# A change to a kernel

A Trainium2 kernel in raw Bass. Each change is traced through the code before it is run; then its result is given, and at the end why.

## The inputs

From the reference program:

~~~python
D_MODEL = 1024
BATCH = 1
SEQ = 512
DEPTH = 1
HEAD_DIM = 64
FOX_HEADS = 8
SB_HEADS = 4
POOL_GROUPS = 4
POOL_WINDOWS = (2, 4, 8, 16)
POOL_GROUP_DIM = 64
FOX_W = FOX_HEADS * HEAD_DIM
SB_W = SB_HEADS * HEAD_DIM
POOL_W = POOL_GROUPS * POOL_GROUP_DIM
D_MIX = FOX_W + POOL_W + SB_W
Q_BLOCK = 128
EPS = 1e-6
NEG = -1e30
IN_SPLITS = (
    FOX_W, FOX_W, FOX_W, FOX_W,
    FOX_HEADS,
    POOL_W, POOL_W,
    SB_W, SB_W, SB_W, SB_W,
)
D_IN = sum(IN_SPLITS)
DEPTH_2 = 2
N_A_LAYERS = DEPTH_2 // 2
N_B_LAYERS = DEPTH_2 - N_A_LAYERS
M_HEADS = 4
M_DV = D_MODEL // M_HEADS
M_DK = M_DV // 2
M_CHUNK = 64
GATE_CAP = 15.0
M_QK_W = M_HEADS * M_DK
M_V_W = M_HEADS * M_DV
M_IN_COLS = 2 * M_QK_W + 2 * M_V_W + 2 * M_HEADS
M_SPLITS = [M_QK_W, 2 * M_QK_W, 2 * M_QK_W + M_V_W, 2 * M_QK_W + 2 * M_V_W, 2 * M_QK_W + 2 * M_V_W + M_HEADS]
A_HEAD_DIM = 64
A_Q_HEADS = D_MODEL // A_HEAD_DIM
A_KV_HEADS = 4
A_GROUP = A_Q_HEADS // A_KV_HEADS
WINDOW = 128
PLE_DIM = 256
def setup_inputs(seed=0):
    out = dict(first_inputs(seed))
    for name, value in second_inputs(seed + 1).items():
        if name != "x":
            out[name + "_2"] = value
    return out
def setup_inputs(seed=0):
    import zlib
    import numpy as np
    out = dict(_drawn_inputs(seed))
    spreads = {}
    factors = {'norm_g': 4.388,
     'q_norm_g': 31.036,
     'k_norm_g': 26.308,
     'pool_scale': 22.882,
     'a_b_igate_2': 200.0,
     'a_head_norm_g_2': 200.0,
     'kv_b_2': 8.0,
     'b_b_q_2': 47.857,
     'b_sinks_2': 8.0,
     'b_b_o_2': 4.247,
     'ple_b_gate_2': 8.0,
     'a_b_fgate_2': 8.0}
    for name, (base, spread) in spreads.items():
        noise = np.random.default_rng([zlib.crc32(name.encode()), seed]).standard_normal(out[name].shape)
        drawn = base * np.exp(spread * noise) if base else spread * noise
        out[name] = __import__('jax').numpy.asarray(drawn.astype(out[name].dtype))
    for name, factor in factors.items():
        out[name] = (out[name] * factor).astype(out[name].dtype)
    return out
~~~

## The kernel

This version passes the check below. Parts that the changes do not touch are left out, as marked.

~~~python
from contextlib import ExitStack
import numpy as np
import concourse.bass as bass
from concourse import mybir
F32 = mybir.dt.float32
F32R = mybir.dt.float32r
I32 = mybir.dt.int32
BF16 = mybir.dt.bfloat16
ACT = mybir.ActivationFunctionType
ALU = mybir.AluOpType
P = 128
T = 512
NT = T // P
D = 1024
KD = D // P
D_FF = 4 * D
HALF_FF = D_FF // 2 // P
HD = 64
FOX_HEADS, SB_HEADS, POOL_GROUPS = 8, 4, 4
M_HEADS, M_DK, M_DV = 4, 128, 256
Q_HEADS = 16
POOL_WINDOWS = (2, 4, 8, 16)
PAD = POOL_WINDOWS[-1]
ROPE_DIM, ROPE_THETA = 16, 500000.0
ROPE_APART = 32
ALPHA = float((2 * 2) ** 0.25)
EPS, LN_EPS, CAP = 1e-6, 1e-5, 15.0
QK_SCALE = HD ** -0.5
NEG = -1e30
RAW_SLOTS, W_SLOTS = 2, 4
X_PARTS = 4
# ... lines 32 to 45 stand in the diff
PHASES += [(n.format(0), t, b, e) for n, t, b, e in _MLP]
PHASES += [("rope3", 10, 1, "act"), ("v3", 2, 1, "dve"), ("out3", 8, 1, "dve")]
PHASES += [(n.format(1), t, b, e) for n, t, b, e in _MLP]
class Phase:
    def __init__(self, first, tiles, per_tile, act_before, dve_before, reader):
        self.first, self.tiles, self.per_tile, self.reader = first, tiles, per_tile, reader
        self.blocks = int(tiles * per_tile)
        self.last = first + self.blocks
        self.act_before, self.dve_before = act_before, dve_before
        self.before = act_before if reader == "act" else dve_before
        self.bank_read = {}
def plan():
    out, block, act, dve, held = {}, 0, 0, 0, {}
    for name, tiles, per_tile, reader in PHASES:
        ph = out[name] = Phase(block, tiles, per_tile, act, dve, reader)
        ph.bank_read = dict(held)
# ... lines 62 to 68 left out
PLAN, N_BLOCKS = plan()
def constant_columns():
# ... lines 71 to 81 left out
    count = np.minimum(np.arange(PAD)[None, None, :] + 1.0, window[:, :, None])
# ... lines 83 to 95 left out
    at, cols = {}, []
    for name, a in parts.items():
        a = np.asarray(a, np.float32)
        at[name] = (sum(x.shape[1] for x in cols), a.shape[1])
# ... lines 100 to 128 left out
def build(nc, x, weights, constants, params, positions, ple_in, out):
    with ExitStack() as ctx:
        def sb(name, shape, dt=F32, where=None):
            if where is None:
                return ctx.enter_context(nc.sbuf_tensor(name, shape, dt, side="right"))
            return where.enter_context(nc.sbuf_tensor(name, shape, dt, side="left"))
        def sem(name):
            return ctx.enter_context(nc.semaphore(name))
        X = sb("X", [P, KD, T])
        A_hi = sb("A_hi", [P, KD, T], F32R, ctx)
        A_lo = sb("A_lo", [P, KD, T], F32R, ctx)
        W_raw = sb("W_raw", [P, RAW_SLOTS, KD * P])
        W_hi = sb("W_hi", [P, W_SLOTS, KD * P], F32R, ctx)
        W_lo = sb("W_lo", [P, W_SLOTS, KD * P], F32R, ctx)
        CONST = sb("CONST", [P, CONSTANTS.shape[1]])
        PARAM = sb("PARAM", [P, N_PARAMS])
        SUM, SQSUM = sb("SUM", [P, T]), sb("SQSUM", [P, T])
        SQ = sb("SQ", [P, 2, T])
# ... lines 147 to 149 left out
        SMALL = sb("SMALL", [P, 64])
# ... lines 151 to 153 left out
        HOLD, HOLD_ACT = sb("HOLD", [1, 1 + W_SLOTS]), sb("HOLD_ACT", [1, 20])
# ... lines 155 to 157 left out
        HEAD_MEAN_R = sb("HEAD_MEAN_R", [P, P], F32R)
        with ExitStack() as part:
            QK = sb("QK", [P, 8, T], F32, part)
            SBQ, SBK = sb("SBQ", [P, 2, T], F32, part), sb("SBK", [P, 2, T], F32, part)
            PX = sb("PX", [P, 2, PAD + T], F32, part)
            with ExitStack() as sub:
                SQ_hi, SQ_lo = sb("SQ_hi", [P, 2, T], F32R, sub), sb("SQ_lo", [P, 2, T], F32R, sub)
            V1 = sb("V1", [P, NT, 6, P], F32, part)
            with ExitStack() as sub:
                R_hi, R_lo = sb("R_hi", [P, KD, T], F32R, sub), sb("R_lo", [P, KD, T], F32R, sub)
                RSTD = sb("RSTD", [P, T], F32, sub)
            G1 = sb("G1", [P, 8, T], F32, part)
            WIN, POOLED = sb("WIN", [P, 2, PAD + T], F32, part), MIX
            with ExitStack() as sub:
# ... lines 172 to 177 stand in the diff
                MINUS_R = sb("MINUS_R", [P, 2, P], F32R, sub)
            with ExitStack() as sub:
                ATT = sb("ATT", [P, 2, PACKED], F32, sub)
            with ExitStack() as sub:
                SP_lo = sb("SP_lo", [P, 2, PACKED], F32R, sub)
# ... lines 183 to 186 left out
        with ExitStack() as part:
# ... lines 188 to 193 left out
            DEC = sb("DEC", [P, M_HEADS, PACKED], F32, part)
# ... lines 195 to 220 left out
        PS = ctx.enter_context(nc.psum_tensor("PS", [P, 8, T], F32))
        def const(name, width=None, row=slice(None), skip=0):
            at, full = CONST_AT[name]
            return CONST[row, at + skip:at + skip + (width or full)]
        def param(name, i=0, rows=slice(None)):
            at = PARAM_AT[name][0]
            return PARAM[rows, at + i:at + i + 1]
# ... lines 228 to 232 left out
        w_hi, w_lo = sem("w_hi"), sem("w_lo")
        raw_hi, raw_lo = sem("raw_hi"), sem("raw_lo")
        block_done = sem("block_done")
        sums_read = {"act": sem("sums_read_act"), "dve": sem("sums_read_dve")}
        by_act, by_dve = sums_read["act"], sums_read["dve"]
        a_hi, a_lo = sem("a_hi"), sem("a_lo")
# ... lines 239 to 242 left out
        var_ready, sd_ready = sem("var_ready"), sem("sd_ready")
        rstd_cols, rstd_ready = sem("rstd_cols"), sem("rstd_ready")
# ... lines 245 to 254 stand in the diff
        mix_ready = sem("mix_ready")
        gated = sem("gated")
# ... lines 257 to 259 left out
        qk_sq, qk_lo, qk_ms, qk_sd, qk_normed = (sem("qk_" + n) for n in ("sq", "lo", "ms", "sd", "normed"))
# ... lines 261 to 266 left out
        m_tanh, m_capped, m_soft, m_log_f, m_shifted, m_rows, m_cols_turned, m_cols = (
            sem("m_" + n) for n in ("tanh", "capped", "soft", "log_f", "shifted", "rows", "cols_turned", "cols"))
        m_spread, m_dec, m_scored, m_w, m_weighed, m_var, m_sd, m_normed, m_turned = (
            sem("m_" + n) for n in ("spread", "dec", "scored", "w", "weighed", "var", "sd", "normed", "turned"))
# ... lines 271 to 301 left out
        O_BANK, SPREAD_BANK = 1, 0
# ... lines 303 to 328 left out
        def packed(buffer, slot, j=None, skip=0, width=None):
# ... lines 330 to 365 left out
        A_STAGE = {n: i for i, n in enumerate(["norm", "mixed1", "x1", "mixed2", "ln0", "ln1", "ple0", "mixed3",
                                               "ln2", "ln3"])}
# ... lines 368 to 415 left out
        def _(pe):
            def product(phase, hi, lo, ready, ready_at, beside=None, woven=False,
# ... lines 418 to 471 left out
                def tile(i, j):
# ... lines 473 to 486 left out
                    for b in range(per):
                        slot = (ph.first + j * per + b) % W_SLOTS
                        pe.wait_ge(w_lo, i * per + (ph.first + b + 1))
                        for count, k in enumerate(order):
# ... lines 491 to 495 left out
                            first, last = at == 0, at == per * KD - 1
                            pe.matmul(PS[:, bank, :], W_hi[:, slot, w], hi[:, kk, :], start=first, stop=False)
                            pe.matmul(PS[:, bank, :], W_lo[:, slot, w], hi[:, kk, :], start=False, stop=False)
                            done = pe.matmul(PS[:, bank, :], W_hi[:, slot, w], lo[:, kk, :], start=False, stop=last)
# ... lines 500 to 507 left out
            def value_product(phase, finished):
                ph, banks = PLAN[phase], VALUE_BANKS[phase]
                def multiply(b, t, k):
                    slot, tokens = (ph.first + b) % W_SLOTS, slice(t * P, t * P + P)
                    w = slice(k % 2 * T, k % 2 * T + T)
                    if k == 0 and banks[t] in ph.bank_read:
                        reader, count = ph.bank_read[banks[t]]
                        pe.wait_ge(sums_read[reader], count)
                    out = PS[:, banks[t], :]
                    pe.matmul(out, A_hi[:, k, tokens], W_hi[:, slot, w], start=k == 0, stop=False)
                    pe.matmul(out, A_hi[:, k, tokens], W_lo[:, slot, w], start=False, stop=False)
                    return pe.matmul(out, A_lo[:, k, tokens], W_hi[:, slot, w], start=False, stop=k == KD - 1)
                for b in range(ph.tiles - 1):
                    pe.wait_ge(w_lo, ph.first + b + 1)
                    for k in (2 * b, 2 * b + 1):
                        for t in range(NT):
                            done = multiply(b, t, k)
                    done.then_inc(block_done, 1)
                b = ph.tiles - 1
                pe.wait_ge(w_lo, ph.first + b + 1)
                for t in range(NT):
# ... lines 529 to 534 stand in the diff
                    slot, tokens = (ph.first + b) % W_SLOTS, slice(t * P, t * P + P)
                    w = slice(k % 4 * 2 * P, (k % 4 + 1) * 2 * P)
                    out = PS[:, banks[t // 2], t % 2 * 2 * P:(t % 2 + 1) * 2 * P]
                    first, last = k == 0 and t % 2 == 0, k == KD - 1
                    pe.matmul(out, B_hi[:, k, tokens], W_hi[:, slot, w], start=first, stop=False, skip_group_check=True)
                    pe.matmul(out, B_hi[:, k, tokens], W_lo[:, slot, w], start=False, stop=False, skip_group_check=True)
                    return pe.matmul(out, B_lo[:, k, tokens], W_hi[:, slot, w], start=False, stop=last,
                                     skip_group_check=True)
                pe.wait_ge(w_lo, ph.first + 1)
                for t in range(NT):
                    for k in range(4):
                        done = multiply(0, t, k)
                done.then_inc(block_done, 1)
                between()
                pe.wait_ge(w_lo, ph.first + 2)
                for t in range(NT):
                    for k in range(4, KD):
                        done = multiply(1, t, k)
# ... lines 553 to 626 left out
            def head_norm(i):
                if i == 0:
                    pe.wait_ge(head_mean_in, 1)
                pe.wait_ge(qk_lo, i + 1)
                if i >= 2:
                    pe.wait_ge(qk_normed, i - 1)
                bank = PS[:, beside_bank(i), :]
                pe.matmul(bank, HEAD_MEAN_R[:], SQ_hi[:, i % 2, :], start=True, stop=False)
                pe.matmul(bank, HEAD_MEAN_R[:], SQ_lo[:, i % 2, :], start=False, stop=True).then_inc(qk_ms, 1)
# ... lines 636 to 774 left out
            def late_tile(i, bank, tiles=range(KD)):
                ph = PLAN["late1"]
                slot = (ph.first + i) % W_SLOTS
                pe.wait_ge(w_lo, ph.first + i + 1)
                for k in tiles:
                    w = slice(k * P, k * P + P)
                    pe.matmul(PS[:, bank, :], W_hi[:, slot, w], A_hi[:, k, :], start=k == 0, stop=False)
                    pe.matmul(PS[:, bank, :], W_lo[:, slot, w], A_hi[:, k, :], start=False, stop=False)
# ... lines 783 to 793 stand in the diff
                        pe.wait_ge(mix_ready, KD + FOX_HEADS // 2)
                    for j in range(NT):
                        if c == 0 and j == 2:
                            pe.wait_ge(by_act, late + 2)
# ... lines 798 to 806 left out
                def sums(h):
                    def add(part, j):
                        moving = packed(part, h % 2, j)
                        mm = pe.matmul(packed_scores(h, j), MINUS_R[:, 0, :], moving, start=False, stop=True,
                                       skip_group_check=True)
                        for i in range(j):
                            mm = pe.matmul(packed_scores(h, i, (j - i) * P), MINUS_R[:, 1, :], moving, start=False,
                                           stop=True, skip_group_check=True)
                        return mm
                    pe.wait_ge(sb_sp_hi, h + 1)
                    for j in (1, 2, 3, 0):
                        add(SP_hi, j)
                    pe.wait_ge(sb_sp_lo, h + 1)
                    for j in (1, 2):
                        add(SP_lo, j)
                    add(SP_lo, 3).then_inc(sb_summed, 1)
                    add(SP_lo, 0).then_inc(sb_summed, 1)
                def weigh(c):
                    pe.wait_ge(sb_att_later, 2 * c + 2)
                    for j in (1, 2, 3, 0):
                        if j == 0:
                            pe.wait_ge(sb_att, 2 * c + 2)
                        for h in (2 * c, 2 * c + 1):
                            half = slice(h % 2 * HD, h % 2 * HD + HD)
                            mm = pe.matmul(PS[half, 6 + c, j * P:T], V1[:, j, 4 + c, half], packed(ATT, h % 2, j),
# ... lines 832 to 844 stand in the diff
                pe.wait_ge(by_act, late + 4)
                pool_product(0)
# ... lines 847 to 854 left out
                pe.wait_ge(by_act, late + 6)
# ... lines 856 to 936 left out
            def from_a(phase, stage, beside=None, woven=False, between=None, by_halves=False, apart=False, order=range(KD)):
                product(phase, A_hi, A_lo, a_lo, KD * A_STAGE[stage], beside=beside, woven=woven,
                        between=between, by_halves=by_halves, apart=apart, order=order)
            def from_embedded(phase, beside=None, woven=False):
                product(phase, B_hi, B_lo, a_lo, KD * A_STAGE["ple0"], beside=beside, woven=woven)
            def project(l, half, i, k):
                ph = PLAN[f"proj{l}" + half]
                slot, bank = ph.first % W_SLOTS, PROJECTION_BANKS[i]
                if k == 0:
                    if i == 0:
                        pe.wait_ge(p_lo, l + 1)
                        pe.wait_ge(w_lo, ph.first + 1)
                    if bank in ph.bank_read:
                        reader, count = ph.bank_read[bank]
                        pe.wait_ge(sums_read[reader], count)
# ... lines 952 to 955 left out
                if k == 1:
                    mm.then_inc(block_done if i == ph.tiles - 1 else proj_part, 1)
            def mlp(l):
                for half, letter in enumerate("ab"):
                    from_a(f"up{l}{letter}", f"ln{2 * l}", woven=half == 0)
                    product(f"down{l}{letter}", H_hi, H_lo, h_lo, HALF_FF * (2 * l + half))
                layer_stats(2 * l + 1)
# ... lines 963 to 969 stand in the diff
            pe.wait_ge(qk_normed, 8)
            pe.wait_ge(by_act, PLAN["v1"].before)
            forgetting_attention()
            stick_breaking()
            from_a("out1", "mixed1", order=OUT1_ORDER)
# ... lines 975 to 1001 left out
        def _(act):
            own = Own(act, act_own)
            held, tables = [0], [8]
            def sums(phase, step):
                ph = PLAN[phase]
                def tile(i, j):
                    act.wait_ge(block_done, (i + 1) * int(ph.per_tile) + ph.first)
                    step(i, PS[:, j % ACC, :], ph.before + i)
                grouped(act, ph.tiles, tile, ACC)
# ... lines 1011 to 1030 left out
            def first_norm():
# ... lines 1032 to 1034 left out
                for k in range(KD):
                    if k % (KD // X_PARTS) == 0:
                        act.wait_ge(x_in[k // (KD // X_PARTS)], 16)
                    act.activation(R_hi[:, k, :], X[:, k, :], ACT.Identity, scale=param("norm_g", k)).then_inc(raw_hi, 1)
                act.dma_start(CONST[:, FIRST_CONSTANTS:], constants[:, FIRST_CONSTANTS:]).then_inc(c_rest, 16)
                for k in range(KD):
                    if k >= 3:
                        act.wait_ge(sq_added, k - 2)
                    act.activation(SQ[:, k % 2, :] if k else PS[:, 7, :], X[:, k, :], ACT.Square).then_inc(sq_ready, 1)
                act.wait_ge(p_in, 16)
                act.wait_ge(stats_done, 1)
# ... lines 1046 to 1055 stand in the diff
                if i >= 2:
                    act.wait_ge(qk_normed, i - 1)
                act.activation(MIX[:, i % 2, :], PS[:, 4 + i % 2, :], ACT.Sqrt, bias=EPS_COL[:, 0:1]).then_inc(qk_sd, 1)
            def head_squares(i):
                act.wait_ge(by_dve, i + 1)
                if i >= 2:
# ... lines 1062 to 1074 stand in the diff
                    for n in (i + 2, i + 3):
                        if n < 8:
# ... lines 1077 to 1089 stand in the diff
                    if t < NT - 1:
                        act.wait_ge(finished, t + 1)
                    else:
                        act.wait_ge(block_done, ph.last)
                    groups = dst(t).shape[1]
                    act.activation(dst(t), PS[:, VALUE_BANKS[phase][t], :].rearrange("p (g c) -> p g c", g=groups),
                                   ACT.Copy).then_inc(by_act, 1)
            def into(dst, func, bias=None):
                def step(i, bank, at):
                    b = {} if bias is None else {"bias": param(bias, i)}
                    act.activation(dst(i), bank, func, **b).then_inc(by_act, 1)
# ... lines 1101 to 1109 left out
            def forgetting_attention():
                def exponent(g, h):
                    act.wait_ge(FOX.maxed, g + 1)
                    if g:
                        act.wait_ge(FOX.turned, 2 * g + h - 1)
                    for first, i, width in fox_blocks(g):
                        at = FOX.column(i, h)
                        last = act.activation(PR[:, h, first:first + width], PS[:, score_bank(g, h), first:first + width],
                                              ACT.Exp, bias=SMALL[:, at:at + 1],
                                              accum_out=sum_columns(g // 3)[:, at:at + 1])
                    last.then_inc(FOX.exped, 1)
                def copy(g):
                    width = fox_width(g)
                    act.wait_ge(FOX.turned, 2 * g + 1)
                    if g >= 2:
                        act.wait_ge(FOX.weighed, g - 1)
                    act.activation(PT[:, 2 * (g % 2), 0:width], PS[:, 6, 0:width], ACT.Copy).then_inc(FOX.read_by_act, 1)
                for g in range(FOX.steps):
# ... lines 1128 to 1134 stand in the diff
                widen(FOX, FOX.pairs - 1)
            def window_attention():
                def mixed(p):
                    act.wait_ge(mix_ready, 3 * KD + p + 1)
                    act.activation(A_hi[:, p, :], MIX[:, 0, :], ACT.Copy).then_inc(a_hi, 1)
                def exponent(v, h):
# ... lines 1141 to 1143 left out
                    if v >= 4:
                        act.wait_ge(SWA.turned, v - 3)
# ... lines 1146 to 1174 left out
            def stick_breaking():
# ... lines 1176 to 1181 left out
                def softplus_pair(c):
# ... lines 1183 to 1191 left out
                    for h in (2 * c, 2 * c + 1):
                        z = packed(ATT, h % 2)
                        act.activation(z, z, ACT.Ln, bias=1.0).then_inc(sb_soft, 1)
                def softplus_hi(h):
                    act.wait_ge(sb_sp1, h + 1)
                    act.activation(packed(SP_hi, h % 2), packed(ATT, h % 2), ACT.Copy).then_inc(sb_sp_hi, 1)
                def late_gate_in(at, i, gates):
                    ph = PLAN["late1"]
                    act.wait_ge(block_done, ph.first + at + i + 1)
                    act.activation(G1[:, gates + i, :], PS[:, (6, 7)[(i + at // 4) % 2], :], ACT.Copy).then_inc(by_act, 1)
# ... lines 1202 to 1208 stand in the diff
                softplus_hi(1)
                late_gate_in(2, 1, 6)
                load_table(ACT.Exp)
# ... lines 1212 to 1226 left out
                    split(mixed1(k), k, 1, mix_ready, KD + k + 1)
                split(mixed1(6), 6, 1, mix_ready, KD + 5)
# ... lines 1229 to 1239 stand in the diff
                act.wait_ge(by_act, PLAN["qk2"].act_before + 1)
                act.activation(MG[:, 1, :], MG[:, 0, :], ACT.Tanh, scale=1.0 / CAP).then_inc(m_tanh, 1)
                act.wait_ge(m_capped, 1)
                fg = slice(32, 32 + M_HEADS)
                log_one_plus_exp(MG[fg, 0, :], MG[fg, 2, :]).then_inc(m_soft, 1)
                act.wait_ge(m_log_f, 1)
                act.activation(ROWS[:, 3, :], MG[fg, 1, :], ACT.Copy).then_inc(m_shifted, 1)
            def memory_columns():
# ... lines 1248 to 1250 left out
                act.activation(MCOL[:, :, 1, :], cols[:, :, 1, :], ACT.Exp, scale=-2.0).then_inc(m_cols, 1)
                act.wait_ge(m_cols, 1)
            def decays(heads):
                for h in heads:
                    act.wait_ge(m_spread, h + 1)
                    plain = spread_bank(h)
                    for j in range(NT):
# ... lines 1258 to 1260 left out
                        last = act.activation(packed(DEC, h, j, 0, P), PS[:, plain + 1, j * P:j * P + P], ACT.Exp, bias=u)
                    last.then_inc(m_dec, 1)
            def matrix_memory():
                load_table(ACT.Sqrt)
                def normed(h, half):
# ... lines 1266 to 1269 left out
                    for i in (2 * half, 2 * half + 1):
                        act.activation(H2F[:, h, i, :], memory_out(h, i), ACT.Identity,
                                       scale=SMALL[:, 12 + 4 * h + i:13 + 4 * h + i],
                                       bias=SMALL[:, 48 + i:49 + i]).then_inc(m_normed, 1)
# ... lines 1274 to 1299 left out
            def layer_norm(n, g, b, stage):
# ... lines 1301 to 1313 left out
                for k in range(KD):
# ... lines 1315 to 1318 left out
                    if k == 3:
                        act.activation(X[:, 0, :], X[:, 0, :], ACT.Identity, scale=param(g, 0),
                                       bias=param(b, 0)).then_inc(x_home, 1)
# ... lines 1322 to 1342 left out
            def embed(l):
# ... lines 1344 to 1358 left out
                for i in range(KD - 1):
                    act.wait_ge(block_done, ph.first + i + 1)
# ... lines 1361 to 1363 left out
                act.wait_ge(block_done, ph.last)
                gate(KD - 1, PS[:, HALF_BANKS[1], HALVES[1]], None)
            def rope(i, bank, at):
                if i >= 2:
                    act.wait_ge(roped, i - 1)
                for to in range(0, P, ROPE_APART):
                    rows, swapped = slice(to, to + ROPE_APART), slice(to ^ ROPE_APART, (to ^ ROPE_APART) + ROPE_APART)
                    last = act.activation(PS[rows, 4 + i % 2, :], bank[swapped], ACT.Identity,
                                          bias=param("b_rope", i, swapped))
                last.then_inc(rope_swapped, 1)
                act.activation(RAWQ[:, i % 2, :], bank, ACT.Identity, bias=param("b_rope", i)).then_inc(by_act, 1)
# ... lines 1375 to 1381 stand in the diff
                act.wait_ge(rows_zeroed, 1)
                act.wait_ge(fox_rows, 3)
# ... lines 1384 to 1394 left out
            act.wait_ge(by_dve, PLAN["out1"].before + 1)
            act.activation(X1_hi[:], X[:, 0, :], ACT.Copy).then_inc(x1_hi, 1)
# ... lines 1397 to 1432 left out
        def _(dve):
# ... lines 1434 to 1484 left out
            def first_norm():
# ... lines 1486 to 1488 left out
                    dve.scalar_tensor_tensor(out=R_lo[:, k, :], in0=X[:, k, :], scalar=param("norm_g", k),
                                             in1=R_hi[:, k, :].bitcast(F32), op0=ALU.mult,
                                             op1=ALU.subtract).then_inc(raw_lo, 1)
# ... lines 1492 to 1502 left out
                for k in range(KD):
# ... lines 1504 to 1506 left out
                    dve.scalar_tensor_tensor(out=MIX[:, k % 2, :], in0=X[:, k, :], scalar=param("norm_g", k), in1=PS[:, 6, :],
                                             op0=ALU.mult, op1=ALU.mult).then_inc(mix_ready, 1)
                    if k:
# ... lines 1510 to 1515 stand in the diff
            def running_sum(out, rows_in):
                n = out.shape[0]
                return dve.tensor_tensor_scan(out, MEAN[0:n, :], rows_in, 0.0, ALU.mult, ALU.add)
            def fox_gates():
# ... lines 1520 to 1528 left out
                for part in range(3):
                    dve.tensor_copy(FF_PART[:, part, :], FF[:, 0, :]).then_inc(fox_rows, 1)
# ... lines 1531 to 1538 left out
            def fox_qk():
                for i in range(2):
                    head_low(i)
                for i in range(8):
# ... lines 1543 to 1546 left out
                    g = GK[:, 0:1] if i < 4 else param("k_norm_g")
                    dve.scalar_tensor_tensor(out=QK[:, i, :], in0=QK[:, i, :], scalar=g, in1=inverse, op0=ALU.mult,
                                             op1=ALU.mult).then_inc(qk_normed, 1)
# ... lines 1550 to 1560 stand in the diff
                bias = PARAM[:, at:at + 2 * P].unsqueeze(1).broadcast_to([P, 2, 2 * P])
                if g == 0:
                    dve.wait_ge(v3_summed, 1)
                else:
                    dve.wait_ge(block_done, ph.last)
# ... lines 1566 to 1568 left out
            def forgetting_attention():
                def maxima(g):
# ... lines 1571 to 1573 left out
                    for n, (at, i, width) in enumerate(blocks):
                        last = dve.tensor_reduce(SMALL[:, raw_at + 2 * n:raw_at + 2 * n + 2],
# ... lines 1576 to 1614 left out
            def window_attention():
# ... lines 1616 to 1657 left out
                for g in range(2 * SWA.pairs):
# ... lines 1659 to 1669 left out
                    if c == 0 and p >= 2:
                        low_part(p - 2, stage_at, MIX[:, 0, :])
                copy(SWA.steps - 1)
                inverse(SWA.pairs - 1)
                low_part(SWA.pairs - 2, stage_at, MIX[:, 0, :])
# ... lines 1675 to 1682 stand in the diff
                for s in range(steps):
                    rows = slice(HD, P) if s == steps - 1 else slice(0, P)
                    own.wait()
                    own(dve.tensor_tensor(WIN[rows, dst, PAD:], src[rows, PAD:], src[rows, PAD - 2 ** s:PAD + T - 2 ** s],
# ... lines 1687 to 1950 left out
            def copy_constants():
                dve.wait_ge(c_rest, 16)
                dve.tensor_copy(HEAD_MEAN_R[:], const("head_mean")).then_inc(head_mean_in, 1)
                dve.tensor_copy(MINUS_R[:, 0, :], const("minus_later"))
                dve.tensor_copy(MINUS_R[:, 1, :], const("minus_one")).then_inc(minus_in, 1)
                dve.tensor_copy(IDENT_B[:], const("ident"))
# ... lines 1957 to 1963 left out
            first_norm()
            fox_qk()
# ... lines 1966 to 1972 stand in the diff
            angles()
            residual("out1", split_first=True)
            for count, k in enumerate([*range(1, KD), 0]):
                dve.wait_ge(a_hi, KD * A_STAGE["x1"] + count + 1)
                dve.tensor_tensor(A_lo[:, k, :], X[:, k, :], A_hi[:, k, :].bitcast(F32), ALU.subtract).then_inc(a_lo, 1)
# ... lines 1978 to 1993 left out
def _blocks(w):
    k, m = w.shape
    if m % P:
        w = np.concatenate([w, np.zeros((k, P - m % P), w.dtype)], 1)
        m = w.shape[1]
    return w.reshape(k // D, KD, P, m // P, P).transpose(3, 0, 2, 1, 4).reshape(-1, P, D)
def _token_blocks(w):
    k = D // w.shape[1]
    return w.reshape(KD // k, k, P, D // k).transpose(0, 2, 1, 3).reshape(KD // k, P, D)
def _columns(v):
    return np.asarray(v).reshape(-1, P).T
def lay_out(a):
    a = {k: np.asarray(v) for k, v in a.items()}
    wi = a["w_in"][0]
    edges = np.cumsum([0, 512, 512, 512, 512, 8, 256, 256, 256, 256, 256, 256])
    fq, fk, fv, fg, ff, px, pg, sq, sk, sv, sg = (wi[:, s:e] for s, e in zip(edges[:-1], edges[1:]))
    wm = a["a_w_in_2"][0]
    gates2 = np.zeros((D, P), wm.dtype)
    gates2[:, 0:4] = wm[:, 3072:3076]
    gates2[:, 32:36] = wm[:, 3076:3080]
    q_cols = np.concatenate([np.arange(h * HD, h * HD + HD) for h in Q_ORDER])
    half, rest = ROPE_DIM // 2, ROPE_DIM + ROPE_APART - ROPE_DIM // 2
# ... lines 2016 to 2023 stand in the diff
        w = a["ple_w_proj_2"][l].reshape(2, P, 2, 4, P)
        proj = w.transpose(2, 1, 3, 0, 4).reshape(2, P, D)
# ... lines 2026 to 2033 left out
    stream += list(mlp(0))
    stream += [_blocks(w) for w in (a["kv_w_2"][:, k_rope], a["b_w_q_2"][0][:, q_rope])]
    stream += [_token_blocks(a["kv_w_2"][:, 256:512]), _blocks(a["b_w_o_2"][0][q_cols])]
    stream += list(mlp(1))
    def col(v, at=0):
# ... lines 2039 to 2044 stand in the diff
    for g in range(POOL_GROUPS):
        r = slice(g % 2 * HD, g % 2 * HD + HD)
# ... lines 2047 to 2053 stand in the diff
        "head_g": _columns(a["a_head_norm_g_2"]),
        "b_rope": _columns(np.concatenate([a["kv_b_2"][k_rope], a["b_b_q_2"][0][q_rope]])),
        "b_v": np.broadcast_to(a["kv_b_2"][256:512][None, :], (P, 2 * P)), "sinks": sinks, "b_o": _columns(a["b_b_o_2"]),
        "w_pool": pool.reshape(P, -1),
# ... lines 2058 to 2084 left out
~~~

## The check

Each version is built for the chip and then run in the instruction-level simulator with its race detector on. The run must end, and the outputs must be finite and agree with the reference within bounds. A version can fail by a data race, a semaphore race, a deadlock, NaN or inf, wrong values, a read of memory that it has not written, or a refusal by the build. The simulator fills memory that was never written with NaN and refuses most reads of bytes that still belong to an earlier tile.

## Change 1, to the kernel above

~~~diff
--- before.py
+++ after.py
@@ -32,14 +32,15 @@
 WOVEN = 3
 ACC = 4
 PROJECTION_BANKS = (0, 1, 3, 7)
-VALUE_BANKS = {"v1": (4, 5, 6, 7), "v2a": (1, 2, 3, 0), "v2b": (4, 5, 6, 7), "v3": (6, 7)}
+VALUE_BANKS = {"sbv1": (0, 1, 2, 3), "v1": (4, 5, 6, 7), "v2a": (1, 2, 3, 0), "v2b": (4, 5, 6, 7), "v3": (6, 7)}
 VALUE_BANKS.update({f"proj{l}{half}": PROJECTION_BANKS for l in range(2) for half in "ab"})
 PACKED_AT = {0: 0, 1: T, 3: T + 3 * P, 2: 2 * T}
 PACKED = 2 * T + 2 * P
+SBV_TILES, SBV_WIDTH, GATE_BANK = 3, 2 * P + 8, 3
 OUT1_ORDER = (0, 1, 2, 3, 6, 7, 4, 5)
 _MLP = [("proj{0}a", 4, 0.25, "act"), ("up{0}a", 16, 1, "act"), ("down{0}a", 8, 2, "dve"), ("up{0}b", 16, 1, "act"),
         ("down{0}b", 8, 2, "dve"), ("proj{0}b", 4, 0.25, "act"), ("gate{0}", 8, 1, "dve")]
-PHASES = [("qk1", 8, 1, "dve"), ("sbfg1", 11, 1, "act"), ("v1", 4, 1, "act"),
+PHASES = [("qk1", 8, 1, "dve"), ("sbv1", 4, 0.75, "act"), ("sbfg1", 8, 1, "act"), ("v1", 4, 1, "act"),
           ("late1", 6, 1, "act"), ("out1", 8, 1, "dve"),
           ("qk2", 9, 1, "act"), ("v2a", 4, 1, "act"), ("v2b", 4, 1, "act"), ("o2", 8, 1, "act"),
           ("out2", 8, 1, "dve")]
@@ -172,6 +173,7 @@
                 NEG_C = sb("NEG_C", [P, FOX_HEADS, T], BF16, sub)
                 with ExitStack() as prelude:
                     FF = sb("FF", [FOX_HEADS, 3, T], F32, prelude)
+                    FFT = sb("FFT", [P, NT, P // NT], F32, prelude)
                     FF_PART = sb("FF_PART", [FOX_HEADS, 3, T], BF16, prelude)
                 PR, PT = sb("PR", [P, 2, T], F32, sub), sb("PT", [P, 4, T], F32, sub)
                 SHARE, TO_TURN = sb("SHARE", [P, T], F32, sub), sb("TO_TURN", [P, T], F32, sub)
@@ -245,10 +247,9 @@
         mean_cols, mean_held, tokens_summed = sem("mean_cols"), sem("mean_held"), sem("tokens_summed")
         centred, normed, x_ready, x_home = sem("centred"), sem("normed"), sem("x_ready"), sem("x_home")
         act_own, dve_own = sem("act_own"), sem("dve_own")
-        turned = sem("turned")
+        sbv_summed, ff_zeroed, ff_turned, ff_taken = (sem(n) for n in ("sbv_summed", "ff_zeroed", "ff_turned", "ff_taken"))
         v1_summed, v2a_summed, v2b_summed = sem("v1_summed"), sem("v2a_summed"), sem("v2b_summed")
         v3_summed = sem("v3_summed")
-        v_ready = sem("v_ready")
         zeroed, hold_set = sem("zeroed"), sem("hold_set")
         ones_set = sem("ones_set")
         rows_zeroed = sem("rows_zeroed")
@@ -529,6 +530,36 @@
                     for k in (2 * b, 2 * b + 1):
                         done = multiply(b, t, k)
                     done.then_inc(block_done if t == NT - 1 else finished, 1)
+            def values_and_gates():
+                ph, stage_at = PLAN["sbv1"], KD * A_STAGE["norm"]
+                def multiply(k, t):
+                    slot, tokens = (ph.first + k // SBV_TILES) % W_SLOTS, slice(t * P, t * P + P)
+                    w = slice(k % SBV_TILES * SBV_WIDTH, (k % SBV_TILES + 1) * SBV_WIDTH)
+                    bank = VALUE_BANKS["sbv1"][t]
+                    if k == 0:
+                        reader, count = ph.bank_read[bank]
+                        pe.wait_ge(sums_read[reader], count)
+                    out = PS[:, bank, 0:SBV_WIDTH]
+                    pe.matmul(out, A_hi[:, k, tokens], W_hi[:, slot, w], start=k == 0, stop=False)
+                    pe.matmul(out, A_hi[:, k, tokens], W_lo[:, slot, w], start=False, stop=False)
+                    return pe.matmul(out, A_lo[:, k, tokens], W_hi[:, slot, w], start=False, stop=k == KD - 1)
+                for k in range(KD):
+                    pe.wait_ge(a_lo, stage_at + k + 1)
+                    if k % SBV_TILES == 0:
+                        pe.wait_ge(w_lo, ph.first + k // SBV_TILES + 1)
+                    if k // SBV_TILES == KD // SBV_TILES:
+                        continue
+                    for t in range(NT):
+                        done = multiply(k, t)
+                    if k % SBV_TILES == SBV_TILES - 1:
+                        done.then_inc(block_done, 1)
+                for t in range(NT):
+                    for k in range(KD // SBV_TILES * SBV_TILES, KD):
+                        done = multiply(k, t)
+                    done.then_inc(block_done if t == NT - 1 else sbv_summed, 1)
+            def turn_fox_gates():
+                pe.wait_ge(by_act, PLAN["sbv1"].before + NT)
+                pe.transpose(PS[:, GATE_BANK, 0:P], FFT[:].rearrange("p t c -> p (t c)"), const("ident")).then_inc(ff_turned, 1)
             def window_values(between):
                 ph, banks = PLAN["v3"], VALUE_BANKS["v3"]
                 def multiply(b, t, k):
@@ -783,11 +814,6 @@
                     done = pe.matmul(PS[:, bank, :], W_hi[:, slot, w], A_lo[:, k, :], start=False, stop=k == KD - 1)
                 if tiles[-1] == KD - 1:
                     done.then_inc(block_done, 1)
-            def turn_late_values(i):
-                pe.wait_ge(by_act, PLAN["late1"].before + 1 + i)
-                for t in range(NT):
-                    mm = pe.transpose(PS[:, 6 + i, t * P:t * P + P], SQ[:, i, t * P:t * P + P], const("ident"))
-                mm.then_inc(turned, 1)
             def stick_breaking():
                 def scores(c):
                     if c == 0:
@@ -832,13 +858,9 @@
                                            start=j == 1, stop=j == 0, skip_group_check=True)
                     mm.then_inc(sb_weighed, 1)
                 late = PLAN["late1"].before
-                turn_late_values(0)
                 scores(0)
-                turn_late_values(1)
                 pe.wait_ge(minus_in, 1)
-                pe.wait_ge(v_ready, 1)
                 late_tile(2, 6)
-                pe.wait_ge(v_ready, 2)
                 late_tile(3, 7)
                 sums(0)
                 sums(1)
@@ -963,7 +985,16 @@
             def embed(l):
                 from_a(f"gate{l}", f"ln{2 * l + 1}", woven=True, by_halves=l == 1)
             raw_product()
-            from_a("sbfg1", "norm", lambda i: [head_norm(i), head_norm(i + 1)] if i in (0, 2, 4, 6) else None)
+            values_and_gates()
+            def beside_gates(i):
+                if i == 0:
+                    turn_fox_gates()
+                if i == 1:
+                    pe.wait_ge(ff_taken, NT)
+                if i in (0, 2, 4, 6):
+                    head_norm(i)
+                    head_norm(i + 1)
+            from_a("sbfg1", "norm", beside_gates)
             pe.wait_ge(qk_normed, 8)
             value_product("v1", v1_summed)
             pe.wait_ge(fox_gates_in, 96)
@@ -1046,10 +1077,25 @@
                 act.activation(SMALL[:, RSTD_AT:RSTD_AT + NT], PS[:, 5, 0:NT], ACT.Sqrt, bias=EPS_COL[:, 0:1]).then_inc(sd_ready, 1)
                 for k in range(KD):
                     split(MIX[:, k % 2, :], k, 0, mix_ready, k + 1)
-            def take_fox_gates(bank):
-                act.activation(FF[:, 0, :], bank[0:FOX_HEADS], ACT.Identity, bias=param("b_f", 0, slice(0, FOX_HEADS))).then_inc(by_act, 1)
+            def values_and_gates():
+                ph = PLAN["sbv1"]
+                act.wait_ge(ff_zeroed, 1)
+                for t in range(NT):
+                    if t < NT - 1:
+                        act.wait_ge(sbv_summed, t + 1)
+                    else:
+                        act.wait_ge(block_done, ph.last)
+                    bank = VALUE_BANKS["sbv1"][t]
+                    act.activation(V1[:, t, NT:NT + 2, :], PS[:, bank, 0:2 * P].rearrange("p (g c) -> p g c", g=2), ACT.Copy)
+                    act.activation(FFT[:, t, 0:FOX_HEADS], PS[:, bank, 2 * P:SBV_WIDTH], ACT.Copy).then_inc(by_act, 1)
+            def take_fox_gates():
+                act.wait_ge(ff_turned, 1)
+                for t in range(NT):
+                    rows = slice(t * P // NT, t * P // NT + FOX_HEADS)
+                    act.activation(FF[:, 0, t * P:t * P + P], PS[rows, GATE_BANK, 0:P], ACT.Identity,
+                                   bias=param("b_f", 0, rows)).then_inc(ff_taken, 1)
             def fox_gates():
-                act.wait_ge(by_act, PLAN["sbfg1"].act_before + 1)
+                act.wait_ge(ff_taken, NT)
                 log_one_plus_exp(FF[:, 1, :], FF[:, 0, :]).then_inc(fox_soft, 1)
             def head_sd(i):
                 act.wait_ge(qk_ms, i + 1)
@@ -1062,13 +1108,15 @@
                     act.wait_ge(qk_ms, i - 1)
                 act.activation(SQ_hi[:, i % 2, :], QK[:, i, :], ACT.Square)
                 act.activation(PS[:, 6 + i % 2, :], QK[:, i, :], ACT.Square).then_inc(qk_sq, 1)
-            def gates_sb_pool(i, bank, at):
-                if not isinstance(i, int) or i >= 7:
-                    act.activation(G1[:, i - 7, :], bank, ACT.Copy).then_inc(by_act, 1)
-                elif i == 0:
-                    take_fox_gates(bank)
+            def gates_sb(i, bank, at):
+                if i >= 4:
+                    act.activation(G1[:, i - 4, :], bank, ACT.Copy).then_inc(by_act, 1)
+                elif i < 2:
+                    act.activation(SBQ[:, i, :], bank, ACT.Copy, scale=QK_SCALE).then_inc(by_act, 1)
                 else:
-                    sb_pool(i - 1, bank, at)
+                    act.activation(SBK[:, i - 2, :], bank, ACT.Copy).then_inc(by_act, 1)
+                if i == 1:
+                    take_fox_gates()
                 if i in (0, 2, 4, 6):
                     for n in (i, i + 1):
                         head_sd(n)
@@ -1077,13 +1125,6 @@
                             head_squares(n)
                 if i == 7:
                     fox_gates()
-            def sb_pool(i, bank, at):
-                if i < 2:
-                    act.activation(SBQ[:, i, :], bank, ACT.Copy, scale=QK_SCALE).then_inc(by_act, 1)
-                elif i < 4:
-                    act.activation(SBK[:, i - 2, :], bank, ACT.Copy).then_inc(by_act, 1)
-                else:
-                    act.activation(PX[:, i - 4, PAD:], bank, ACT.Copy).then_inc(by_act, 1)
             def token_values(phase, finished, dst):
                 ph = PLAN[phase]
                 for t in range(NT):
@@ -1128,7 +1169,7 @@
                     exponent(g, 0)
                     exponent(g, 1)
                     if g == 0:
-                        late_value(0)
+                        late_pool(0)
                     elif g % 3 == 0:
                         widen(FOX, g // 3 - 1)
                     copy(g)
@@ -1202,7 +1243,7 @@
                 def late_silu(at, gates):
                     act.wait_ge(by_act, PLAN["late1"].before + at + 2)
                     act.activation(G1[:, gates:gates + 2, :], G1[:, gates:gates + 2, :], ACT.Silu).then_inc(late_gates, 1)
-                late_value(1)
+                late_pool(1)
                 softplus_pair(0)
                 softplus_hi(0)
                 late_gate_in(2, 0, 6)
@@ -1229,11 +1270,10 @@
                 late_silu(4, 4)
                 for k, count in ((7, 6), (4, 7), (5, 8)):
                     split(mixed1(k), k, 1, mix_ready, KD + count)
-            def late_value(i):
+            def late_pool(i):
                 ph = PLAN["late1"]
-                act.wait_ge(qk_ms, 8)
                 act.wait_ge(block_done, ph.first + i + 1)
-                act.activation(SQ[:, i, :], PS[:, (SPREAD_BANK, 2)[i], :], ACT.Copy).then_inc(by_act, 1)
+                act.activation(PX[:, i, PAD:], PS[:, (SPREAD_BANK, 2)[i], :], ACT.Copy).then_inc(by_act, 1)
             def memory_gates_in(bank):
                 act.activation(MG[:, 0, :], bank[0:36], ACT.Identity, bias=param("b_gates", 0, slice(0, 36))).then_inc(by_act, 1)
             def memory_gates():
@@ -1375,7 +1415,8 @@
             first_norm()
             for n in (0, 1):
                 head_squares(n)
-            sums("sbfg1", gates_sb_pool)
+            values_and_gates()
+            sums("sbfg1", gates_sb)
             act.wait_ge(by_act, PLAN["v1"].before)
             act.activation(G1[:, 0:4, :], G1[:, 0:4, :], ACT.Silu).then_inc(late_gates, 1)
             def fox_gate_rows():
@@ -1510,6 +1551,7 @@
                         low_part(k - 1, 0, MIX[:, (k - 1) % 2, :])
                 low_part(KD - 1, 0, MIX[:, (KD - 1) % 2, :])
                 scaled_qk(KD - 1)
+                dve.memset(FFT[:], 0.0).then_inc(ff_zeroed, 1)
             def scaled_qk(i):
                 dve.wait_ge(block_done, i + 1)
                 dve.tensor_tensor(QK[:, i, :], PS[:, i % ACC, :], RSTD[:], ALU.mult).then_inc(by_dve, 1)
@@ -1550,11 +1592,6 @@
                     if i in (0, 2, 4):
                         head_low(i + 2)
                         head_low(i + 3)
-            def store_late_values():
-                for i in range(2):
-                    dve.wait_ge(turned, i + 1)
-                    dve.tensor_copy(V1[:, :, NT + i, :],
-                                    PS[:, 6 + i, :].rearrange("p (t f) -> p t f", t=NT)).then_inc(v_ready, 1)
             def window_values(g):
                 ph = PLAN["v3"]
                 at = PARAM_AT["b_v"][0]
@@ -1675,8 +1712,8 @@
                 mix(SWA.pairs - 1)
                 low_part(SWA.pairs - 1, stage_at, MIX[:, 0, :])
             def pool(c):
+                dve.wait_ge(by_act, PLAN["late1"].before + c + 1)
                 if c == 0:
-                    dve.wait_ge(by_act, PLAN["sbfg1"].act_before + 7)
                     own(dve.memset(WIN[:, :, 0:PAD], 0.0))
                 src, dst = PX[:, c, :], 0
                 steps = POOL_WINDOWS[2 * c + 1].bit_length() - 1
@@ -1966,7 +2003,6 @@
             fox_gates()
             dve.wait_ge(late_gates, 1)
             forgetting_attention()
-            store_late_values()
             pool(0)
             stick_breaking()
             own.wait()
@@ -2016,8 +2052,13 @@
     in_head = np.concatenate([np.arange(0, half), np.arange(ROPE_DIM, rest), np.arange(half, ROPE_DIM), np.arange(rest, HD)])
     q_rope = np.concatenate([h * HD + in_head for h in Q_ORDER])
     k_rope = np.concatenate([h * HD + in_head for h in range(256 // HD)])
-    stream = [_blocks(w) for w in (fq, fk, ff, sq, sk, px, fg)] + [_token_blocks(fv)]
-    stream += [_blocks(w) for w in (sv, sg, pg, a["w_out"][0], gates2, wm[:, 0:1024])]
+    values = np.zeros((SBV_TILES * SBV_TILES * P, SBV_WIDTH), wi.dtype)
+    values[:D] = np.concatenate([sv, ff], 1)
+    values = values.reshape(SBV_TILES, SBV_TILES, P, SBV_WIDTH).transpose(0, 2, 1, 3).reshape(SBV_TILES, P, -1)
+    values = np.concatenate([values, np.zeros((SBV_TILES, P, D - values.shape[2]), wi.dtype)], 2)
+    stream = [_blocks(w) for w in (fq, fk)] + [values]
+    stream += [_blocks(w) for w in (sq, sk, fg)] + [_token_blocks(fv)]
+    stream += [_blocks(w) for w in (px, sg, pg, a["w_out"][0], gates2, wm[:, 0:1024])]
     stream += [_token_blocks(wm[:, 1024:1536]), _token_blocks(wm[:, 1536:2048])]
     stream += [_blocks(w) for w in (wm[:, 2048:3072], a["a_w_out_2"][0])]
     def mlp(l):
@@ -2039,6 +2080,7 @@
         c = np.zeros((P, 1), np.float32)
         c[at:at + v.size, 0] = v
         return c
+    b_f = sum(col(a["b_f"][0], t * P // NT) for t in range(NT))
     b_gates = col(a["a_b_igate_2"][0])
     b_gates[32:36, 0] = a["a_b_fgate_2"][0]
     pool = np.zeros((P, 2, P), np.float32)
@@ -2047,7 +2089,7 @@
         pool[r, g // 2, r] = a["w_pool"][0, g]
     sinks = np.broadcast_to(a["b_sinks_2"][0][np.array(Q_ORDER)][None, :], (P, Q_HEADS))
     parts = {
-        "norm_g": _columns(a["norm_g"]), "b_f": col(a["b_f"][0]),
+        "norm_g": _columns(a["norm_g"]), "b_f": b_f,
         "q_norm_g": np.concatenate([a["q_norm_g"][0]] * 2)[:, None],
         "k_norm_g": np.concatenate([a["k_norm_g"][0]] * 2)[:, None],
         "pool_scale": _columns(a["pool_scale"]), "b_gates": np.concatenate([b_gates, b_gates], 1),
~~~

### Trace

1. Hunks in order.
 - Phases: `sbv1` is added (4 tiles, 0.75 block each, banks 0 to 3), `sbfg1` shrinks from 11 to 8, and there are new width constants with `GATE_BANK` 3.
 - SBUF: `FFT` [128, 4, 32] f32 joins `prelude`.
 - Semaphores: `turned` and `v_ready` go; `sbv_summed`, `ff_zeroed`, `ff_turned` and `ff_taken` arrive.
 - PE: `values_and_gates` and `turn_fox_gates` are added, `turn_late_values` and its waits go, and `beside_gates` replaces the lambda.
 - ACT: `values_and_gates` writes `V1[:, t, 4:6, :]` and `FFT`; `take_fox_gates` reads bank 3; `gates_sb` replaces `gates_sb_pool`; `late_pool` writes `PX`.
 - DVE: `FFT` memset, `store_late_values` removed, `pool` waits on late1.
 - Host: the weight stream is reordered, and `b_f` is repeated at rows 0, 32, 64, 96.

2. Stream against phases. The new order is fq, fk (8 blocks), values (3), sq, sk, fg (2+2+4 = 8), fv (4), px, sg, pg (6). The phases give 8, int(4*0.75) = 3, 8, 4, 6. Total before: 8+11+4+6 = 29; after: 8+3+8+4+6 = 29. Each value block holds 3*264 = 792 columns, padded to 1024. Row k sits in block k // 3 at column k % 3 * 264, as `slice(k % SBV_TILES * SBV_WIDTH, ...)` reads it. The host and PE layouts agree.

3. PE loop of `values_and_gates`. k = 0..2 use block 0 and increment `block_done` at k = 2; k = 3..5 likewise. k = 6 waits for block 2 and continues, and k = 7 only waits for a_lo. The last loop runs k = 6, 7 for each t, giving three `sbv_summed` increments and a third `block_done`. ACT waits `sbv_summed` 1, 2, 3, then `block_done` at `ph.last`. The counts meet. A 264-column f32 output is 1056 bytes, inside one 2 KiB bank, and each bank has a single start.

4. Gate transposition. `FFT` rearranged gives column t*32 + c, so the transposed row t*32 + h holds head h for tokens of tile t. ACT reads rows 0, 32, 64, 96 plus 8 and writes `FF[:, 0, t*128:...]`, and the bias sits at the same rows. Columns 8 to 31 are zeroed by DVE, and ACT waits `ff_zeroed` before writing 0 to 7. PE waits `by_act` at before + 4, the increment of the last FFT write. The layout and hand-offs are sound.

5. Could `beside_gates(1)` deadlock? It waits `ff_taken` 4, which ACT reaches in step i == 1 after `block_done` of tile 1. If `beside(i)` follows tile i, this proceeds, and bank 3 is free before tile 3. The call site in `product` is left out, so the point stays undecided.

6. `FFT` bytes. Measured from the base of the R buffers: `R_hi` 0 to 16384, `R_lo` to 32768, `RSTD` to 34816. In the same space: `G1` to 16384, `WIN` (2*528*4 = 4224) to 20608, `NEG_C` to 28800, `FF` to 34944, `FFT` to 35456. `FFT` begins 128 bytes past `RSTD`. The memset also follows `scaled_qk(KD - 1)`. No clash arises with the R buffers.

7. `V1` bytes. `SQ_hi` and `SQ_lo` are allocated in a `sub` that closes, and the next left-side allocation is `V1`, at the same base. From that base: `SQ_hi` slot 0 is 0 to 2048, slot 1 is 2048 to 4096; `SQ_lo` slot 0 is 4096 to 6144, slot 1 is 6144 to 8192. `V1` has 6*128*4 = 3072 bytes per t, and groups 4 and 5 start 2048 bytes into it. So t = 0 writes 2048 to 3072, the first half of `SQ_hi[:, 1, :]`. t = 1 writes 5120 to 6144, the second half of `SQ_lo[:, 0, :]`. t = 2 (8192 to 9216) and t = 3 (11264 to 12288) lie above both.

8. Are the squares finished when ACT writes `V1`? ACT runs `head_squares(0)` and `(1)`, then `values_and_gates()`. Squares 1 fills `SQ_hi[:, 1, :]` and increments `qk_sq`. DVE then forms the low parts in `head_low(0)` and `head_low(1)` at the start of `fox_qk()`, after `first_norm()` and its final FFT memset. PE reads both buffers in `head_norm(0)` and `head_norm(1)`, behind `pe.wait_ge(qk_lo, i + 1)`.

9. Which waits stand before ACT's first V1 write? Only `act.wait_ge(ff_zeroed, 1)` and `act.wait_ge(sbv_summed, 1)`. `ff_zeroed` is raised by the memset, which precedes `head_low` on the DVE queue and so proves nothing about it. `sbv_summed` comes from PE matmuls that wait for `a_lo`, `w_lo` and bank readers (`by_dve` up to the eighth qk tile), all at or before `scaled_qk(7)`. No `qk_lo` or `qk_ms` wait appears. So ACT's write of bytes 2048 to 3072 is unordered with the `head_low(1)` read of `SQ_hi` slot 1, and the t = 1 write is unordered with the `head_low(0)` write of `SQ_lo` slot 0. The body of `head_low` is omitted, but `qk_lo` and the PE operand show that it produces `SQ_lo`.

10. The PE side is even firmer. `beside_gates(0)` first calls `turn_fox_gates`, which waits `by_act` for all four V1 tiles, and then `head_norm(0)` and `(1)`. These read `SQ_hi` slot 1 and `SQ_lo` slot 0 after ACT's V1 stores. Even where DVE wins the race, the head means are built partly from sb values. Later, `head_squares(3)` overwrites the stored V1 tile 0 columns too.

11. Why was this safe before? V1 groups 0 to 3 come from `v1`, behind `pe.wait_ge(qk_normed, 8)`. Groups 4 and 5 came from `store_late_values`, after the forgetting attention. That removed block carried the protection, and the new early store has none.

12. Remaining places. `PX` is now written in late1, and `pool(c)` waits `late1.before + c + 1`, matching `late_pool`'s increments. `late_tile(2, 6)` and `(3, 7)` lose `v_ready`, but banks 6 and 7 are no longer used by late transposes. Other guards on those banks are in omitted lines.

13. Weighing. The V1 overlay on `SQ_hi`/`SQ_lo` is met first, as unordered ACT and DVE accesses during head normalisation, present on every schedule. Wrong values would follow from the same overlay if no race were reported. The race detector should stop the run, so a data race is forecast.

Verdict before the run: it fails with a data race (chance of passing: 4 in 100).

### Result

The version failed with a data race.

~~~text
RaceCondition: Single-core race (core 0)
WRITE(V1) without proper synchronization with prior op READ(SQ_hi) which is DVE instruction #59, but this WRITE is only synchronized with DVE instructions through #57.
Prior Instruction I-8975 : DVE TensorTensor wait:S[qk_sq]>=2 out=[dt.float32r@SQ_lo_set+512:[[1024, 128], [1, 512]]] in=[dt.float32@PS_set+3584:[[4096, 128], [1, 512]], dt.float32@SQ_hi_set+512:[[1024, 128], [1, 512]]] op=AluOpType.subtract  update:S[qk_lo]++1
Current Instruction I-7319 : ACT Activation wait:S[sbv_summed]>=1 out=[dt.float32@V1_set+512:[[3072, 128], [1, 256]]] in=[dt.float32@PS_set:[[4096, 128], [1, 256]], 0, 1, 0] func=ActivationFunctionType.Copy 
~~~

## Trying a fix

Steps 7 and 9 found this fault. The WRITE to V1_set+512 is the t = 0 store of groups 4 and 5, held by ff_zeroed >= 1 and sbv_summed >= 1. The READ of SQ_hi_set+512, DVE instruction #59, is head_low(1), past the #57 that ACT has seen.

~~~diff
--- before.py
+++ after.py
@@ -162,7 +162,8 @@
             SBQ, SBK = sb("SBQ", [P, 2, T], F32, part), sb("SBK", [P, 2, T], F32, part)
             PX = sb("PX", [P, 2, PAD + T], F32, part)
+            V1 = sb("V1", [P, NT, 6, P], F32, part)
             with ExitStack() as sub:
+                sb("SQ_SKIP", [P, 4, T], F32, sub)
                 SQ_hi, SQ_lo = sb("SQ_hi", [P, 2, T], F32R, sub), sb("SQ_lo", [P, 2, T], F32R, sub)
-            V1 = sb("V1", [P, NT, 6, P], F32, part)
             with ExitStack() as sub:
                 R_hi, R_lo = sb("R_hi", [P, KD, T], F32R, sub), sb("R_lo", [P, KD, T], F32R, sub)
@@ -1104,5 +1105,5 @@
                 act.activation(MIX[:, i % 2, :], PS[:, 4 + i % 2, :], ACT.Sqrt, bias=EPS_COL[:, 0:1]).then_inc(qk_sd, 1)
             def head_squares(i):
-                act.wait_ge(by_dve, i + 1)
+                act.wait_ge(by_dve, PLAN["qk1"].tiles)
                 if i >= 2:
                     act.wait_ge(qk_ms, i - 1)
~~~

V1 now has bytes of its own. The squares lie at 8192 to 16384 after it, under R_hi slots 4 to 7 and G1 slots 4 to 7. Waiting for by_dve 8 puts them after the raw product, and G1's upper half is filled only in late1, after qk_normed 8. Peak space does not grow. The main risk is a second fault in the new gate hand-off or in the bank guards of late1, whose lines are partly left out. Chance of passing: 67 in 100.

The patched version passed the check.

The printed allocations give `V1` and the squares separate bytes, and the pass bears this out. It does not test the wait apart from the move, and the patched version was not run on a chip. The patch cures the fault. `head_squares` now waits for `by_dve` 8 because its buffers lie under `R_hi`, which gives up starting the first squares before the eighth `scaled_qk`. The whole change is kept. That `block_done` 8 comes after the last matmul that reads `R_hi` rests on `raw_product`, whose body is left out; the check found no race there.

## Why change 1 failed

The deciding rule is from the code: bytes that two buffers share belong to the earlier contents until the last read and write of those contents, and a store of the new contents needs an order after all of them. The access that the run reported is the read of `SQ_hi` slot 1 by DVE's `head_low(1)`; PE's `head_norm` reads the same bytes later still, and `head_squares(3)` writes them again. Before the change both stores into `V1` came after `qk_normed` 8.

A chip would be harmed (not run). If `head_low(1)` reads `SQ_hi` slot 1 before the store, PE adds sb values to a low part made from the true squares, and the head means are wrong. If the store comes first, the low part is the square less the sb value, so that sum largely cancels the error. Either way `head_squares(3)`, later on ACT's own queue, overwrites the stored `V1` columns that `weigh` needs. The Trainium skill's architecture overview calls unsynchronised access to the same memory a real hazard.

The trace in hindsight. The forecast was right, by the right cause. Steps 7 and 9 decided it and hold. Step 5 rested on the left-out call site in `product`. Step 9 inferred the omitted `head_low` body, and the message confirms that it reads `SQ_hi` and raises `qk_lo`. The patched version keeps the step 5 wait unchanged, so that doubt closes as far as a simulator pass goes. The wrong values of step 10 were not seen, since the race ended the run; they share this cause, and the patched version lacks it.

To carry over. When a change moves a store into an overlaid buffer to an earlier phase, map the store's bytes onto the buffers that had that space before and look for an order, direct or through other engines, after every access to those bytes of each. Where later accesses of the old buffer are still to come while the stored contents are still needed, as here, either give the two separate bytes or keep the store after those accesses.
